# A change to a kernel

A Trainium2 kernel in raw Bass. Each change is traced through the code before it is run; then its result is given, and at the end why.

## The inputs

From the reference program:

~~~python
D_MODEL = 1024
BATCH = 1
SEQ = 256
DEPTH = 2
HEAD_DIM = 64
MOBA_HEADS = (D_MODEL // 2) // HEAD_DIM
MOBA_WIDTH = MOBA_HEADS * HEAD_DIM
DIFF_HEADS = (D_MODEL // 2) // (2 * HEAD_DIM)
DIFF_V_DIM = 2 * HEAD_DIM
DIFF_WIDTH = DIFF_HEADS * DIFF_V_DIM
MIX_WIDTH = MOBA_WIDTH + DIFF_WIDTH
IN_WIDTH = 3 * MOBA_WIDTH + 3 * DIFF_WIDTH
MOBA_BLOCK = 256
MOBA_TOPK = 3
MOBA_Q_CHUNK = 64
DENSE_Q_BLOCK = 128
ROPE_THETA = 500000.0
ROPE_DIM = HEAD_DIM // 4
D_FF = -(-(8 * D_MODEL) // (3 * 256)) * 256
N_MOD = 6
EPS = 1e-6
N_MEM = 256
D_MIX = D_MODEL
SB_HEADS = 8
SB_HEAD_DIM = (D_MIX // 2) // SB_HEADS
SB_WIDTH = SB_HEADS * SB_HEAD_DIM
SB_BLOCK = 128
RET_HEADS = 4
RET_HEAD_DIM = (D_MIX // 2) // RET_HEADS
RET_WIDTH = RET_HEADS * RET_HEAD_DIM
RET_CHUNK = 128
ROPE_BASE = 10000.0
IN_COLS = 3 * SB_WIDTH + 4 * RET_WIDTH
XA_HEADS = 4
XA_HEAD_DIM = D_MODEL // XA_HEADS
PEER_HEADS = 8
PEER_NKEYS = 128
PEER_N_EXPERTS = PEER_NKEYS * PEER_NKEYS
PEER_DQ = 256
def setup_inputs(seed=0):
    out = dict(first_inputs(seed))
    for name, value in second_inputs(seed + 1).items():
        if name != "x":
            out[name + "_2"] = value
    return out
def setup_inputs(seed=0):
    import zlib
    import numpy as np
    out = dict(_drawn_inputs(seed))
    spreads = {}
    factors = {'norm_mix': 3.203,
     'moba_q_norm': 5.181,
     'moba_k_norm': 5.237,
     'moba_out_norm': 3.075,
     'diff_q_norm': 4.977,
     'diff_k_norm': 4.772,
     'diff_subln': 3.96,
     'norm_ffn': 3.014,
     'mix_norm_2': 3.706,
     'sb_norm_2': 4.706,
     'ret_norm_2': 6.039,
     'xa_norm_2': 8.0,
     'mem_norm_2': 8.0,
     'peer_norm_2': 10.475,
     'final_norm_2': 31.993}
    for name, (base, spread) in spreads.items():
        noise = np.random.default_rng([zlib.crc32(name.encode()), seed]).standard_normal(out[name].shape)
        drawn = base * np.exp(spread * noise) if base else spread * noise
        out[name] = __import__('jax').numpy.asarray(drawn.astype(out[name].dtype))
    for name, factor in factors.items():
        out[name] = (out[name] * factor).astype(out[name].dtype)
    return out
~~~

## The kernel

This version passes the check below. Parts that the changes do not touch are left out, as marked.

~~~python
import math
from contextlib import ExitStack
import numpy as np
import concourse.bass as bass
from concourse import mybir
P = 128
F32 = mybir.dt.float32
F32R = mybir.dt.float32r
U32 = mybir.dt.uint32
BF16 = mybir.dt.bfloat16
F16 = mybir.dt.float16
I32 = mybir.dt.int32
# ... lines 13 to 16 left out
D = 1024
DEPTH = 2
# ... lines 19 to 21 left out
NRAW = 3
# ... lines 23 to 31 left out
        self.sem, self.by, self.n, self.value, self.known = sem, by, 0, {}, False
    def mark(self, key):
        self.n += self.by
        if not self.known:
            self.value[key] = self.n
        return self.sem, self.by
    def at(self, key):
        return self.sem, self.value[key] if self.known else 1
    def has(self, key):
        return key in self.value
# ... lines 42 to 50 left out
    def wait_ge(self, sem, value):
        if self.past.get(sem, 0) < value:
            self.past[sem] = value
            self.e.wait_ge(sem, value)
class Banks:
    def __init__(self):
        self.where, self.held, self.turn = {}, {}, 0
    def rewind(self):
        self.held, self.turn = {}, 0
    def take(self, key, b):
        if b is None:
            b = 4 + self.turn % 4
            self.turn += 1
        before = self.held.get(b)
        self.held[b] = key
        self.where[key] = b
        return b, before
# ... lines 68 to 76 left out
def lists(a):
# ... lines 78 to 96 left out
    units = []
    ffn = []
# ... lines 99 to 115 left out
def program(nc, a, out):
    ctx = ExitStack()
    signals = []
    def signal(name, by=1):
        s = Signal(ctx.enter_context(nc.semaphore(name)), by)
        signals.append(s)
        return s
    base = 16512
    arena = ctx.enter_context(nc.sbuf_tensor("arena", [P, (229344 - base) // 4], F32))
    def at(name, off, n, dt):
        return nc.alloc_sbuf_tensor_at(name, [P, n], dt, offset=base + off)
# ... lines 127 to 138 left out
    SM = at("small", 204800, 2000, F32)
# ... lines 140 to 142 left out
    bank = [ctx.enter_context(nc.psum_tensor(f"bank{i}", [P, 512], F32)) for i in range(8)]
    banks = Banks()
    def psum(key):
        return bank[banks.where.get(key, 0)]
    def ag(o, n):
        return AG[:, o:o + n]
# ... lines 149 to 152 left out
    IDN = SM[:, 0:128]
    IOTA = SM[:, 128:256]
    TI, TJ, GHI, GLO = (at(n, 204800 + 4 * o, 512, F16).rearrange("p (n c) -> p n c", c=2)
                        for n, o in (("ti", 256), ("tj", 512), ("ghi", 768), ("glo", 1464)))
# ... lines 157 to 173 stand in the diff
    ROWG = ag(8192, 512)
    CS = ag(8704, 64)
# ... lines 176 to 178 left out
    POSF = ag(8914, 2)
    XN = ag(9216, 2048)
# ... lines 181 to 187 stand in the diff
    SBV, RV, SRG, RING, OO2, KT, VM = 15104, 16128, 17152, 18176, 21248, 23296, 25344
    QTX, PB, PTB = 8960, 13056, 14592
# ... lines 190 to 192 left out
    def gcols(l, i):
        return COLS[:, l * 64 + 24 + i * 8:l * 64 + 32 + i * 8]
# ... lines 195 to 201 stand in the diff
    order_of = {u: (main, i, NRAW) for i, u in enumerate(main)}
    order_of.update({u: (side, i, 2) for i, u in enumerate(side)})
    stages = []
    for l in range(DEPTH):
# ... lines 206 to 216 left out
    ends.update({("ffn", l): first["ffn", l] + 32 for l in range(DEPTH)})
    ends.update({("mix2", l): first["wout2", l] + 3 for l in range(DEPTH)})
    ends.update({("x", l): first["wo", l] + 3 for l in range(DEPTH)})
    ends.update({("peer", l): first["pv", l] + 63 for l in range(DEPTH)})
    chain = [("mix1", 0), ("ffn", 0), ("mix1", 1), ("ffn", 1)] + [(x, l) for l in range(DEPTH) for x in ("mix2", "x", "peer")]
# ... lines 222 to 228 stand in the diff
    d_kout = signal("k_out", 16)
    d_kvout = [signal(f"kv_out{l}", 16) for l in range(DEPTH)]
    d_kv, d_k2, d_keys = signal("kv_in", 16), signal("in_const2", 16), signal("in_keys", 16)
    d_spill = [signal(f"spill{t}", 16) for t in range(2)]
    d_back = [signal(f"back{t}", 16) for t in range(2)]
    d_out = [signal(f"out{i}", 16) for i in range(4)]
    unit, hi_read, turned, scored, valued, modsum, gated = (signal(x) for x in (
        "pe_unit", "pe_hi_read", "pe_turned", "pe_scored", "pe_valued", "pe_modsum", "pe_gated"))
    hi, took_a, squared, part_hi, a_set, a_soft = (signal(x) for x in (
        "act_hi", "act_took", "act_squared", "act_part_hi", "act_setup", "act_soft"))
    lo, took_v, part_lo, mac, v_set, normal, v_soft, roped_v, top, hot = (signal(x) for x in (
        "dve_lo", "dve_took", "dve_part_lo", "dve_mod", "dve_setup", "dve_norm", "dve_soft", "dve_rope", "dve_top",
# ... lines 241 to 247 stand in the diff
        on.wait_ge(d_raw[slot[u][1]].sem, 16 * (i // n + 1))
    def fence(on, stage):
        on.wait_ge(*lo.at(min(before[stage] + 1, total - 1)))
        if stage == ("mix2", 0):
# ... lines 252 to 264 stand in the diff
            on.wait_ge(*(p_add if i < 2 else normal).at((*stage, "x", i)))
        else:
            on.wait_ge(*took_v.at(("y", *stage, i)))
    def y_done(on, stage, i):
        on.wait_ge(*unit.at(ends[stage] if i == 3 else ("y", *stage, i)))
# ... lines 270 to 273 left out
    def region(on, l, u):
# ... lines 275 to 280 left out
        if u >= 38:
            on.wait_ge(*took_v.at(("top", l, 1)))
        if u >= 58:
            on.wait_ge(*took_v.at(("hot", l, 0, 31)))
            on.wait_ge(*gated.at((l, 0, 31)))
    def tensor(e, on):
        used = [0]
        def clear(key, b=None):
            b, held = banks.take(key, b)
            if took_a.has(held):
                on.wait_ge(*took_a.at(held))
# ... lines 292 to 304 stand in the diff
            on.wait_ge(*hi.at(k))
            return k
        def a_unit(key, H, L, ready, between=None, b=None):
            k = take()
            b = clear(key, b)
# ... lines 310 to 328 left out
            m.then_inc(*unit.mark(k))
            return k
        def b_unit(keys, H, L, half, ready, b=(None, None), between=None):
# ... lines 332 to 402 left out
        def turn_all(name, src, dg):
            on.wait_ge(*normal.at((*name, "diag")))
            for q in range(4):
                turn(name, q, src, dg)
        def first_mixer(l):
            name = ("mix1", l)
            if l == 0:
                turn_all(("m", 0), MEM, DG[1])
# ... lines 411 to 421 stand in the diff
                    b = clear(("qt", l, n, t), (n * 2 + t) % 4)
                    on.wait_ge(*roped_v.at((l, n, "rope")))
                    for c in range(4):
                        m = e.transpose(bank[b][:, c * 128:(c + 1) * 128],
# ... lines 426 to 490 left out
            def fill(f):
                if f < 4:
# ... lines 493 to 496 left out
                    b_unit([("V", l, f // 2, t) for t in range(2)], MTH, MTL, f % 2, ready, b=(2, 3),
                           between=None if l else lambda: step(f * n + 1))
# ... lines 499 to 504 left out
            for f in range(8 if l else 4):
                fill(f)
# ... lines 507 to 513 stand in the diff
            turn(name, q, ag(o, 2048), None)
        def project(name, stage, o):
            for i in range(4):
                c_unit(stage, HTH, HTL, i * 512, i == 0, i == 3, lambda: normed(on, name, i))
                if i == 1:
                    out_part(name, o, 2)
# ... lines 520 to 526 stand in the diff
            for i in range(11):
# ... lines 528 to 684 left out
        def peer(l):
# ... lines 686 to 703 left out
            def gate(half, g):
# ... lines 705 to 714 left out
            for u in range(64):
# ... lines 716 to 727 left out
                def between():
                    for g in due:
                        gate(0, g)
# ... lines 731 to 748 left out
    def scalar(e, on):
        at, used = [0], [0]
# ... lines 751 to 760 left out
        def take():
            k = used[0]
            used[0] += 1
            upto(k + 1)
            return k
        def squares(name, slot_, src, junk, ready):
            ss = ST[:, 16 * slot_:16 * slot_ + 4]
            for i in range(4):
# ... lines 769 to 771 left out
                e.activation(junk[:, (i % 2) * 512:(i % 2 + 1) * 512], src[:, i * 512:(i + 1) * 512], ACT.Square,
                             scale=1.0 / 32, accum_out=ss[:, i:i + 1]).then_inc(*squared.mark((*name, i)))
        def turn_scaled(key, scale, H, free):
            on.wait_ge(*turned.at(key))
            free()
            for k in range(2):
                c = 2 * key[-1] + k
                e.activation(H[:, c * 256:(c + 1) * 256], psum(key)[:, k * 256:(k + 1) * 256], ACT.Copy,
# ... lines 780 to 792 stand in the diff
                        e.activation(TMP[:, c * 256:(c + 1) * 256], ps[:, k * 256:(k + 1) * 256], ACT.Identity,
                                     scale=scale[:, c:c + 1], bias=bias[:, c:c + 1]).then_inc(*took_a.mark((*name, q)))
                    on.wait_ge(*took_a.at((*name, q)))
                else:
                    on.wait_ge(*took_v.at((*name, q)))
                free()
                split(HTH[:, q * 512:(q + 1) * 512], TMP[:, q * 512:(q + 1) * 512], (*name, q))
        def copy(dst, key, ready):
            ready()
            e.copy(dst, psum(key)[:, :]).then_inc(*took_a.mark(key))
# ... lines 803 to 812 left out
        def memory_key(k, i):
            key = ("K", 0, i)
            on.wait_ge(*unit.at(k))
# ... lines 816 to 820 left out
        last_h = [0]
        def first_mixer(l):
            name = ("mix1", l)
            def since():
                if l:
                    fence(on, name)
            def query(n):
                for t in range(2):
# ... lines 829 to 832 left out
                    dst = ag(QKT + n * 1024, 1024).rearrange("p (c t n) -> p c t n", c=4, t=2)[:, :, t]
                    e.activation(dst, psum(key)[:, :].rearrange("p (c n) -> p c n", c=4), ACT.Copy,
                                 scale=GQ[:, l * 4 + n:l * 4 + n + 1]).then_inc(*took_a.mark(key))
# ... lines 836 to 842 left out
            for nb in range(6):
# ... lines 844 to 850 left out
                for t in range(2):
# ... lines 852 to 860 left out
                    dst = ag((PRQ + nb * 1024 if nb < 4 else PRV + (nb - 4) * 1024) + t * 512, 512)
# ... lines 862 to 894 left out
            for i in range(16):
# ... lines 896 to 903 left out
                if i == 10:
                    head_squares(("o1", l, 0), [o[:, 0:512] for o in os], [TMP[:, 0:512], TMP[:, 512:1024]],
                                 lambda t: on.wait_ge(*took_v.at(("o", l, t))))
# ... lines 907 to 923 left out
            last_h[0] = take()
        def feed_forward(l):
            name = ("ffn", l)
# ... lines 927 to 933 stand in the diff
                    upto(k + 2)
            for i in range(11):
                k = take()
                upto(k + 2)
                on.wait_ge(*unit.at(k))
# ... lines 939 to 945 left out
                on.wait_ge(*took_v.at(("u", l, i)))
                if i >= 2:
                    on.wait_ge(*unit.at(down_of(l, i - 2)))
# ... lines 949 to 953 left out
        def second_mixer(l):
            name = ("mix2", l)
            def since():
# ... lines 957 to 978 left out
            for i in range(14):
# ... lines 980 to 982 left out
                if i < 4:
                    key = ("f", l, i)
                    e.activation(ag((SBQ, SBK)[i % 2] + (i // 2) * 512, 512), psum(key)[:, :], ACT.Copy,
                                 scale=1.0 if i % 2 else 0.125).then_inc(*took_a.mark(key))
# ... lines 987 to 1021 left out
        def cross(l):
            name = ("x", l)
            def since():
# ... lines 1025 to 1069 left out
        def peer(l):
            name = ("peer", l)
            def since():
# ... lines 1073 to 1120 left out
        for i in range(3):
            memory_key(take(), i)
            if i == 0:
                on.wait_ge(*v_set.at("lam"))
                e.activation(ST[:, 32:36], ST[:, 32:36], ACT.Exp).then_inc(*a_set.mark("lam"))
            if i == 1:
                squares(("mix1", 0), 0, XA, XN[:, 0:1024], lambda i: on.wait_ge(*d_x[i // 2].at(0)))
# ... lines 1128 to 1135 left out
    def vector(e, on):
        at, used = [0], [0]
        def upto(k):
            while at[0] < len(units) and (k >= total or at[0] <= place_of[k]):
                u = at[0]
                at[0] += 1
                if units[u][0] == "w":
                    j = number[u]
                    on.wait_ge(*hi.at(j))
                    if j >= NSP:
                        on.wait_ge(*unit.at(j - NSP))
# ... lines 1147 to 1175 stand in the diff
            upto(k + 1)
            return k
        def inverse(name, slot_):
            c = 16 * slot_
# ... lines 1180 to 1187 stand in the diff
            for i in range(2):
                e.tensor_scalar(DG[slot_][:, i * 128:(i + 1) * 128], IDN, ST[:, 16 * slot_ + 6 + i:16 * slot_ + 7 + i],
                                None, ALU.mult).then_inc(*normal.mark((*name, "diag")))
        def rest(key, scale, H, L):
            ps = psum(key)
            on.wait_ge(*took_a.at(key))
            for k in range(2):
                c = 2 * key[-1] + k
                sl = slice(c * 256, (c + 1) * 256)
                e.scalar_tensor_tensor(L[:, sl], ps[:, k * 256:(k + 1) * 256], scale[:, c:c + 1], H[:, sl].bitcast(F32),
                                       ALU.mult, ALU.subtract).then_inc(*took_v.mark(key))
# ... lines 1199 to 1211 stand in the diff
                        e.tensor_scalar(TMP[:, c * 256:(c + 1) * 256], psum(key)[:, k * 256:(k + 1) * 256],
                                        scale[:, c:c + 1], bias[:, c:c + 1], ALU.mult, ALU.add).then_inc(
                                            *took_v.mark(key))
                sl = slice(q * 512, (q + 1) * 512)
                split(HTL[:, sl], TMP[:, sl], HTH[:, sl], key)
        def add(stage, gate):
            late = []
            for i in range(4):
                key = ("y", *stage, i)
                xs = ag((i // 2) * 1024 + (i % 2) * 512, 512)
                y_done(on, stage, i)
                if gate is None:
# ... lines 1224 to 1230 stand in the diff
                xs = ag(1024 + (i % 2) * 512, 512)
                on.wait_ge(*took_v.at(("y", *stage, i)))
                e.tensor_tensor(xs, TMP[:, i * 512:(i + 1) * 512], xs, ALU.add).then_inc(*normal.mark((*stage, "x", i)))
        def head_sums(name, sqs, n, d, col):
            ss = ST[:, col:col + 2 * n]
            for t in range(2):
                on.wait_ge(*a_soft.at((*name, "sq", t)))
                e.tensor_reduce(ss[:, t * n:(t + 1) * n], sqs[t].rearrange("p (n d) -> p n d", n=n), X,
                                ALU.add).then_inc(*normal.mark((*name, "ss", t)))
            on.wait_ge(*normal.at((*name, "ss", 1)))
            e.tensor_scalar(ss, ss, 1.0 / d, EPS, ALU.mult, ALU.add).then_inc(*normal.mark((*name, "mean square")))
        def head_scale(name, os, n, d, col):
            rs = ST[:, col + 2 * n:col + 4 * n]
            on.wait_ge(*inv.at(name))
            for t in range(2):
                o = os[t].rearrange("p (n d) -> p n d", n=n)
                e.tensor_tensor(o, o, rs[:, t * n:(t + 1) * n].unsqueeze(2).broadcast_to([P, n, d]),
                                ALU.mult).then_inc(*normal.mark((*name[:2], "scaled", name[2])))
        def maxima(key, spans, scale, st, ready):
# ... lines 1250 to 1252 left out
            for i, (c0, c1) in enumerate(spans):
                e.tensor_reduce(ST[:, st + 3 * i:st + 3 * i + 1], psum(key)[:, c0:c1], X, ALU.max).then_inc(
# ... lines 1255 to 1257 left out
            if many:
                e.tensor_tensor(m3[:, :, 1], m3[:, :, 0], scale, ALU.mult).then_inc(*v_soft.mark((*key, "nb")))
            else:
                e.tensor_scalar(m3[:, :, 1], m3[:, :, 0], -scale, None, ALU.mult).then_inc(*v_soft.mark((*key, "nb")))
# ... lines 1262 to 1265 left out
        def first_mixer(l):
            name = ("mix1", l)
            v8 = lambda x: x.rearrange("p (n d) -> p n d", n=8)
            def since():
# ... lines 1270 to 1279 stand in the diff
                rs = ST[:, c + 16:c + 32]
                q = ag(PRQ + n * 1024, 1024).rearrange("p (t n d) -> p t n d", t=2, n=8)
# ... lines 1282 to 1289 left out
                if n % 2 == 0:
                    x = 8 * n
                    e.tensor_scalar(QS[:, x:x + 16], rs, 0.125, None, ALU.mult).then_inc(*roped_v.mark((l, n, "scale")))
                    e.tensor_scalar(QN[:, x:x + 16], rs, -0.125, None, ALU.mult).then_inc(*roped_v.mark((l, n, "scale")))
# ... lines 1294 to 1363 left out
            for i in range(16):
# ... lines 1365 to 1386 left out
                    head_scale(("o1", l, 0), [o[:, 0:512] for o in os], 8, 64, 168)
                if i >= 14:
# ... lines 1389 to 1395 stand in the diff
            take()
# ... lines 1397 to 1410 stand in the diff
                    upto(k + 2)
            for i in range(11):
# ... lines 1413 to 1417 left out
                on.wait_ge(*unit.at(k))
# ... lines 1419 to 1422 left out
                e.tensor_tensor(hd, psum(("u", l, i))[:, :], ag(PR + (i % 2) * 512, 512), ALU.mult).then_inc(
                    *took_v.mark(("u", l, i)))
                sl = slice((i % 2) * 512, (i % 2 + 1) * 512)
                split(HIDL[:, sl], hd, HIDH[:, sl], ("hid", l, i))
# ... lines 1427 to 1433 stand in the diff
                fence(on, name)
            diag(name, 0, since)
# ... lines 1436 to 1446 left out
            for i in range(14):
                take()
                if 2 <= i < 10:
# ... lines 1450 to 1456 left out
                    e.scalar_tensor_tensor(w[:, 384:768], psum(key)[:, 0:384], 0.0, w[:, 0:384], ALU.max,
                                           ALU.add).then_inc(*took_v.mark(key))
# ... lines 1459 to 1496 left out
        def cross(l):
            name = ("x", l)
            def since():
# ... lines 1500 to 1518 left out
            def values(h):
                key = ("xo", l, h)
                sl = slice(h * 512, (h + 1) * 512)
# ... lines 1522 to 1596 left out
            e.tensor_scalar(u2, bp, 15, None, ALU.bitwise_and).then_inc(*top.mark((l, "col", t)))
# ... lines 1598 to 1630 left out
        def slots_turned(l, t):
# ... lines 1632 to 1634 left out
            row, col, gate = (ps[:, i * 128:(i + 1) * 128].unsqueeze(2).broadcast_to([P, 128, 2]) for i in range(3))
# ... lines 1636 to 1676 left out
        def peer(l):
# ... lines 1678 to 1711 left out
            def split_weights(v):
                if v < 64:
                    sl = slice((v % 2) * 512, (v % 2 + 1) * 512)
# ... lines 1715 to 1728 left out
        def angles():
# ... lines 1730 to 1751 left out
            e.tensor_scalar(w1, w1, -ROUND, None, ALU.add).then_inc(*done())
            for c in (C1, C2, C3):
                wait()
                e.scalar_tensor_tensor(w0, w1, -c, w0, ALU.mult, ALU.add).then_inc(*done())
            wait()
            e.tensor_scalar(v0[:, :, 0], v0[:, :, 0], math.pi / 2, None, ALU.add).then_inc(*done())
            wait()
            e.tensor_scalar(w0, w0, 3.1415925, -3.1415925, ALU.min, ALU.max).then_inc(*v_set.mark("angle"))
        def rotations():
# ... lines 1761 to 1772 left out
            for t in range(2):
                for c0, c1, d in ((0, 16, 0), (16, 24, 8), (24, 32, 0)):
# ... lines 1775 to 1781 stand in the diff
            for l in range(2):
                e.tensor_tensor(LP[:, l * 128:(l + 1) * 128].rearrange("p (a d) -> p a d", a=2), lv[:, l, :, 0],
                                lv[:, l, :, 1], ALU.mult).then_inc(*v_set.mark("lam products"))
            on.wait_ge(*v_set.at("lam products"))
            e.tensor_reduce(LS, LP.rearrange("p (a d) -> p a d", a=4), X, ALU.add).then_inc(*v_set.mark("lam"))
        def lambdas():
            on.wait_ge(*a_set.at("lam"))
            on.wait_ge(*d_cols.at(0))
            for l in range(2):
# ... lines 1791 to 1794 left out
                e.tensor_scalar(NLAM[:, l:l + 1], NLAM[:, l:l + 1], -li, None, ALU.add).then_inc(*v_set.mark("nlam"))
                c = l * 64 + 16 + 4
                e.tensor_scalar(COLS[:, c:c + 4], COLS[:, c:c + 4], 1.0 - li, None, ALU.mult).then_inc(
                    *v_set.mark("nlam"))
        e.memset(ONES, 1.0).then_inc(*v_set.mark("ones"))
# ... lines 1800 to 1807 left out
        for q in range(4):
            rest(("m", 0, q), COLS[:, 48:56], MTH, MTL)
        take()
# ... lines 1811 to 1818 stand in the diff
            first_mixer(l)
            feed_forward(l)
        for l in range(DEPTH):
# ... lines 1822 to 1827 left out
        for i in range(4):
            e.scalar_tensor_tensor(ag(7168 + i * 512, 512), ag(i * 512, 512), ST[:, 6 + i // 2:7 + i // 2],
                                   ag(6144 + (i % 2) * 512, 512), ALU.mult, ALU.mult).then_inc(*normal.mark(("out", i)))
    def gpsimd(e, on):
        def inverse(name, slot_):
            c = 16 * slot_
            on.wait_ge(*v_set.at("ones"))
            on.wait_ge(*normal.at((*name, "sum")))
            e.tensor_tensor(ST[:, c + 6:c + 8], ST[:, c + 4:c + 6], NHALF[:, 0:2], ALU.pow).then_inc(*inv.mark(name))
        def head_inverse(name, n, col):
            on.wait_ge(*normal.at((*name, "mean square")))
            e.tensor_tensor(ST[:, col + 2 * n:col + 4 * n], ST[:, col:col + 2 * n], NHALF[:, 0:2 * n],
                            ALU.pow).then_inc(*inv.mark(name))
        def add(stage):
            for i in range(2):
                xs = ag(i * 512, 512)
                on.wait_ge(*took_v.at(("y", *stage, i)))
                e.tensor_tensor(xs, TMP[:, i * 512:(i + 1) * 512], xs, ALU.add).then_inc(*p_add.mark((*stage, "x", i)))
# ... lines 1846 to 1859 left out
        def second_mixer(l):
            inverse(("mix2", l), 0)
            sinc, cosc = ag(CST + 512, 512), ag(CST, 512)
            def rotary(i):
                x1, m2 = ag(RT + (i % 2) * 1024, 512), ag(RT + (i % 2) * 1024 + 512, 512)
                dst = ag((RQ, RK)[i // 2] + (i % 2) * 512, 512)
# ... lines 1866 to 1911 left out
    def sync(e, on):
        at, used = [0], [0]
        def fetch(order, i, n):
            if i >= len(order):
                return
            u = order[i]
            if i >= n:
                x = order[i - n]
                if units[x][0] == "w":
                    on.wait_ge(*lo.at(number[x]))
                else:
                    on.wait_ge(*mac.at(units[x][2:]))
            e.dma_start(slot[u][0], units[u][1]).then_inc(*d_raw[slot[u][1]].mark(u))
        def upto(k):
            while at[0] < len(units) and (k >= total or at[0] <= place_of[k]):
# ... lines 1927 to 1943 stand in the diff
            upto(k + 1)
            return k
        def halves(dst, src, done, key):
            for t in range(2):
                e.dma_start(dst[:, t * 1024:(t + 1) * 1024], src[t * P:(t + 1) * P, :]).then_inc(*done[t].mark(key))
        def first_mixer(l):
            if l == 0:
                for _ in range(4):
                    take()
                on.wait_ge(*took_a.at(("K", 0, 3)))
# ... lines 1954 to 1970 stand in the diff
            else:
# ... lines 1972 to 1975 left out
        def feed_forward(l):
# ... lines 1977 to 1991 stand in the diff
            on.wait_ge(*d_kout.at(0))
# ... lines 1993 to 1999 left out
        def peer(l):
# ... lines 2001 to 2009 left out
            on.wait_ge(*unit.at(k - 3))
# ... lines 2011 to 2013 left out
            halves(XA, scratch, d_back, l)
# ... lines 2015 to 2027 stand in the diff
        for l in range(DEPTH):
            first_mixer(l)
            feed_forward(l)
        for l in range(DEPTH):
# ... lines 2032 to 2036 left out
        e.dma_start(ag(6144, 1024), a["gfin"].partition_broadcast(P)).then_inc(*d_gfin.mark(0))
        for i in range(4):
            on.wait_ge(*normal.at(("out", i)))
# ... lines 2040 to 2056 left out
def tables():
# ... lines 2058 to 2072 left out
    c2 = np.concatenate([cos, cos, -sin, sin, *dec, tneg, -np.ones((P, P))], 1)
    return c0.astype(np.float32), c1.astype(np.float32), c2.astype(np.float32)
def lay_out(v):
    v = {k: np.asarray(x) for k, x in v.items()}
    L = DEPTH
    asc = np.ascontiguousarray
# ... lines 2079 to 2087 left out
    c0, c1, c2 = tables()
# ... lines 2089 to 2096 left out
    def col(x):
        return x.reshape(-1, P).T
    cols = []
    for l in range(L):
        cols += [col(v["norm_mix"][l]), col(v["norm_ffn"][l]),
                 col(np.concatenate([np.tile(v["moba_out_norm"][l], 8), np.tile(v["diff_subln"][l], 4)])),
                 col(v["mix_norm_2"][l]), col(np.concatenate([v["sb_norm_2"][l], v["ret_norm_2"][l]])),
# ... lines 2104 to 2110 stand in the diff
                                                               "diff_k_norm")])
    return {
        "const0": c0, "const1": c1, "const2": c2,
# ... lines 2114 to 2119 stand in the diff
        "wq": a_form(v["xa_wq_2"]), "wo": c_form(v["xa_wo_2"]), "pwq": a_form(v["peer_wq_2"]),
        "keys": asc(v["peer_keys_2"].reshape(L, 16, P, P).transpose(0, 3, 1, 2)).reshape(L, P, UN),
        "pu": asc(v["peer_u_2"].reshape(L, P, 64, 2, 8, P).transpose(0, 2, 5, 4, 3, 1)).reshape(L, 64, P, UN),
        "pv": asc(v["peer_v_2"].reshape(L, P, 64, UN).transpose(0, 2, 1, 3)), "gfin": v["final_norm_2"],
# ... lines 2124 to 2135 left out
~~~

## The check

Each version is built for the chip and then run in the instruction-level simulator with its race detector on. The run must end, and the outputs must be finite and agree with the reference within bounds. A version can fail by a data race, a semaphore race, a deadlock, NaN or inf, wrong values, a read of memory that it has not written, or a refusal by the build. The simulator fills memory that was never written with NaN and refuses most reads of bytes that still belong to an earlier tile.

## Change 1, to the kernel above

~~~diff
--- before.py
+++ after.py
@@ -157,17 +157,16 @@
     COLS = SM[:, 1024:1152]
     CC = SM[:, 1152:1160]
     COND = SM[:, 1160:1168]
-    MODC = SM[:, 1168:1264]
-    GQ = SM[:, 1264:1272]
+    MODC = SM[:, 1168:1232]
+    GQ = SM[:, 1232:1240]
     NLAM = SM[:, 1952:1954]
-    ONES = SM[:, 1272:1274]
+    ONES = SM[:, 1240:1368]
     NHALF = SM[:, 1368:1400]
     ST = SM[:, 1400:1880]
     QS, QN = ST[:, 224:256], ST[:, 256:288]
     DG = [SM[:, 256:512], SM[:, 512:768]]
-    GR = [ag(2048 + 2048 * l, 2048) for l in range(DEPTH)]
-    MACC = {(l, c): GR[1] if (l, c) in ((0, 2), (1, 1)) else ag(6144, 2048) for l in range(DEPTH) for c in range(3)}
-    held = {(0, 1): (0, 0), (1, 0): (0, 1), (1, 1): (0, 2), (1, 2): (1, 0)}
+    GATE = [ag(2048 + 1024 * g, 1024) for g in range(2)]
+    MACC = {(l, c): ag(4096 if (l, c) in ((0, 2), (1, 1)) else 6144, 2048) for l in range(DEPTH) for c in range(3)}
     SIDE = [ag(13312, UN), ag(15360, UN)]
     XA = ag(0, 2048)
     MEM = ag(19456, 2048)
@@ -181,7 +180,7 @@
     TMP = ag(11264, 2048)
     ROPE = ag(10496, 512)
     PRQ, PRV, QKT, PR, PTR, OO = 13312, 17408, 19456, 23552, 25088, 26624
-    LAMB = ag(13312, 512)
+    LAMB = ag(21504, 512)
     XN2 = ag(2048, 2048)
     CST, DT, TN = 6144, 7168, 8704
     SBQ, SBK, RQ, RK, RT = 8960, 9984, 11008, 12032, 13056
@@ -195,7 +194,7 @@
     units = lists(a)
     place_of = [u for u, x in enumerate(units) if x[0] == "w"]
     number = {u: k for k, u in enumerate(place_of)}
-    side = [u for u, x in enumerate(units) if x[0] == "m" and x[2] == 1 and x[3] < 2]
+    side = [u for u, x in enumerate(units) if x[0] == "m" and x[2:4] in ((0, 0), (1, 0), (1, 1))]
     main = [u for u in range(len(units)) if u not in set(side)]
     slot = {u: (RAW[:, i % NRAW * UN:(i % NRAW + 1) * UN], i % NRAW, i // NRAW) for i, u in enumerate(main)}
     slot.update({u: (SIDE[i % 2], NRAW + i % 2, i // 2) for i, u in enumerate(side)})
@@ -222,7 +221,7 @@
     before = {x: ends[y] for x, y in zip(chain[1:] + ["end"], chain)}
     d_const, d_cols, d_c1, d_pos, d_rowg, d_lam, d_gfin = (
         signal(f"in_{x}", 16) for x in ("const", "cols", "c1", "pos", "rowg", "lam", "gfin"))
-    d_gout, d_gate = signal("gate_out", 16), signal("gate_in", 16)
+    d_gate = [signal(f"in_gate{g}", 16) for g in range(2)]
     d_x = [signal(f"in_x{t}", 16) for t in range(2)]
     d_mem = [signal(f"in_mem{t}", 16) for t in range(2)]
     d_raw = [signal(f"in_raw{i}", 16) for i in range(NRAW + 2)]
@@ -241,7 +240,6 @@
         "dve_hot"))
     inv, p_add, p_keep, p_mul = (signal(x) for x in ("pool_inverse", "pool_add", "pool_keep", "pool_mul"))
     kv_scratch = [nc.dram_tensor(f"kvs{l}", [P, 4096], F32, kind="Internal").ap() for l in range(DEPTH)]
-    gate_rows = nc.dram_tensor("gs", [2 * DEPTH, D], F32, kind="Internal").ap()
     scratch = nc.dram_tensor("xs", [2 * P, D], F32, kind="Internal").ap()
     def landed(on, u):
         _, i, n = order_of[u]
@@ -252,13 +250,9 @@
             on.wait_ge(*d_kvout[1].at(1))
     def normed(on, name, q):
         on.wait_ge(*(part_lo if name[0] in ("mix1", "ffn") else took_v).at((*name, q)))
-    def shifts(l, c):
-        o = l * 48 + (0 if c == 0 else 24)
+    def shifts(l, part):
+        o = l * 32 + part * 16
         return MODC[:, o:o + 8], MODC[:, o + 8:o + 16]
-    def moved(on, l, c):
-        if c:
-            on.wait_ge(*took_v.at(("mc", l, 1)))
-        on.wait_ge(*took_v.at(("mc", l, c)))
     prior = dict(zip(chain[1:], chain))
     def added(on, stage, i):
         if stage[0] in ("mix1", "ffn"):
@@ -292,13 +286,26 @@
             if took_v.has(held):
                 on.wait_ge(*took_v.at(held))
             return b
-        def modulation(l, c):
-            on.wait_ge(*mac.at((l, c, 7)))
+        def modulation(l, part, b=None):
+            if part == 0:
+                sums = [MACC[l, 0][:, q * 128:(q + 1) * 128] for q in range(16)]
+                on.wait_ge(*mac.at((l, 0, 7)))
+            else:
+                sums = [MACC[l, 1][:, (8 + q) * 128:(9 + q) * 128] for q in range(8)]
+                sums += [MACC[l, 2][:, q * 128:(q + 1) * 128] for q in range(8)]
+                on.wait_ge(*mac.at((l, 1, 7)))
+                on.wait_ge(*mac.at((l, 2, 7)))
             on.wait_ge(*v_set.at("ones"))
-            b = clear(("mc", l, c), None if l or c else 0)
+            b = clear(("mc", l, part), b)
             for q in range(16):
-                m = e.matmul(bank[b][:, q:q + 1], MACC[l, c][:, q * 128:(q + 1) * 128], ONES[:, 0:1], start=True, stop=True)
-            m.then_inc(*modsum.mark((l, c)))
+                m = e.matmul(bank[b][:, q:q + 1], sums[q], ONES[:, 0:1], start=True, stop=True)
+            m.then_inc(*modsum.mark((l, part)))
+        def gate_row(l, g):
+            on.wait_ge(*mac.at((l, 1 + g, 7)))
+            for q in range(2):
+                b = clear(("mg", l, g, q))
+                e.matmul(bank[b][:, :], ONES, MACC[l, 1 + g][:, g * 1024 + q * 512:g * 1024 + (q + 1) * 512], start=True,
+                         stop=True).then_inc(*modsum.mark((l, "gate", g, q)))
         def take():
             k = used[0]
             used[0] += 1
@@ -411,11 +418,11 @@
                 for i in range(3):
                     a_unit(("K", 0, i), MTH, MTL, lambda q: normed(on, ("m", 0), q))
                 turn_all(name, XA, DG[0])
-                modulation(0, 0)
+                modulation(0, 0, 0)
                 a_unit(("K", 0, 3), MTH, MTL, lambda q: normed(on, ("m", 0), q))
             else:
                 modulation(1, 0)
-                modulation(1, 1)
+                gate_row(1, 0)
                 turn_all(name, XA, DG[0])
             def turn_query(n):
                 for t in range(2):
@@ -507,7 +514,7 @@
             for i in range(16 if l else 11, 16):
                 step(i)
             if l == 0:
-                modulation(0, 1)
+                gate_row(0, 0)
             project(("o1", l), ("mix1", l), OO)
         def out_part(name, o, q):
             on.wait_ge(*normal.at((*name, "scaled", q // 2)))
@@ -520,7 +527,8 @@
                     out_part(name, o, 3)
         def feed_forward(l):
             name = ("ffn", l)
-            modulation(l, 2)
+            modulation(l, 1)
+            gate_row(l, 1)
             turn_all(name, XA, DG[0])
             def down(i):
                 c_unit(name, HIDH, HIDL, (i % 2) * 512, i == 0, i == 10, lambda: on.wait_ge(*part_lo.at(("hid", l, i))))
@@ -780,13 +788,13 @@
                              scale=scale[:, c:c + 1]).then_inc(*took_a.mark(key))
         def split(dst, src, key):
             e.activation(dst, src, ACT.Copy).then_inc(*part_hi.mark(key))
-        def turn_moved(name, l, c2, free):
-            bias, scale = shifts(l, c2)
+        def turn_moved(name, l, part, free):
+            bias, scale = shifts(l, part)
             for q in range(4):
                 if q % 2:
                     ps = psum((*name, q))
                     on.wait_ge(*turned.at((*name, q)))
-                    moved(on, l, c2)
+                    on.wait_ge(*took_v.at(("mc", l, part)))
                     free()
                     for k in range(2):
                         c = 2 * q + k
@@ -927,7 +935,7 @@
             def since():
                 fence(on, name)
             squares(name, 0, XA, XN[:, 0:1024], lambda i: (since(), added(on, prior[name], i)))
-            turn_moved(name, l, 2, lambda: on.wait_ge(*unit.at(last_h[0])))
+            turn_moved(name, l, 1, lambda: on.wait_ge(*unit.at(last_h[0])))
             def down(i):
                 k = take()
                 if i < 10:
@@ -1147,29 +1155,35 @@
                     e.tensor_tensor(wlo(j), slot[u][0], whi(j).bitcast(F32), ALU.subtract).then_inc(*lo.mark(j))
                 else:
                     modulate(u, *units[u][2:])
+        reused = {(0, 1): (0, 0), (1, 0): (0, 1), (1, 1): (0, "gate", 1, 1), (1, 2): (1, 0)}
         def modulate(u, l, c, k):
             r, co = slot[u][0], COND[:, k:k + 1]
             landed(on, u)
             if k == 0:
                 on.wait_ge(*a_set.at("cond"))
-                if (l, c) in held:
-                    on.wait_ge(*modsum.at(held[l, c]))
+                if (l, c) in reused:
+                    on.wait_ge(*modsum.at(reused[l, c]))
                 e.tensor_scalar(MACC[l, c], r, co, None, ALU.mult).then_inc(*mac.mark((l, c, k)))
                 return
             on.wait_ge(*mac.at((l, c, k - 1)))
             e.scalar_tensor_tensor(MACC[l, c], r, co, MACC[l, c], ALU.mult, ALU.add).then_inc(*mac.mark((l, c, k)))
-        def columns(l, c):
-            key = ("mc", l, c)
-            dst = MODC[:, l * 48 + c * 16:l * 48 + c * 16 + 16]
-            on.wait_ge(*modsum.at((l, c)))
+        def columns(l, part):
+            key = ("mc", l, part)
+            dst = MODC[:, l * 32 + part * 16:l * 32 + part * 16 + 16]
+            on.wait_ge(*modsum.at((l, part)))
             on.wait_ge(*d_cols.at(0))
-            e.tensor_tensor(dst, psum(key)[:, 0:16], dst, ALU.add).then_inc(
-                *(took_v.mark(key) if c == 1 else normal.mark(key)))
-            if c != 1:
-                g = COLS[:, l * 64 + 4 * c:l * 64 + 4 * c + 8]
-                scale = shifts(l, c)[1]
-                on.wait_ge(*normal.at(key))
-                e.scalar_tensor_tensor(scale, scale, 1.0, g, ALU.add, ALU.mult).then_inc(*took_v.mark(key))
+            e.tensor_tensor(dst, psum(key)[:, 0:16], dst, ALU.add).then_inc(*normal.mark(key))
+            g = COLS[:, l * 64 + 8 * part:l * 64 + 8 * part + 8]
+            scale = shifts(l, part)[1]
+            on.wait_ge(*normal.at(key))
+            e.scalar_tensor_tensor(scale, scale, 1.0, g, ALU.add, ALU.mult).then_inc(*took_v.mark(key))
+        def gate_row(l, g):
+            on.wait_ge(*d_gate[g].at(l))
+            for q in range(2):
+                key = ("mg", l, g, q)
+                sl = slice(q * 512, (q + 1) * 512)
+                on.wait_ge(*modsum.at((l, "gate", g, q)))
+                e.tensor_tensor(GATE[g][:, sl], psum(key)[:, :], GATE[g][:, sl], ALU.add).then_inc(*took_v.mark(key))
         def take():
             k = used[0]
             used[0] += 1
@@ -1180,8 +1194,9 @@
             on.wait_ge(*squared.at((*name, 3)))
             e.scalar_tensor_tensor(ST[:, c + 4:c + 6], ST[:, c:c + 4:2], EPS, ST[:, c + 1:c + 4:2], ALU.add,
                                    ALU.add).then_inc(*normal.mark((*name, "sum")))
-        def diag(name, slot_, free):
+        def diag(name, slot_, free, between=lambda: None):
             inverse(name, slot_)
+            between()
             on.wait_ge(*inv.at(name))
             on.wait_ge(*d_const.at(0))
             free()
@@ -1199,13 +1214,13 @@
         def split(dst, src, high, key):
             on.wait_ge(*part_hi.at(key))
             e.tensor_tensor(dst, src, high.bitcast(F32), ALU.subtract).then_inc(*part_lo.mark(key))
-        def turn_moved(name, l, c2, free):
-            bias, scale = shifts(l, c2)
+        def turn_moved(name, l, part, free):
+            bias, scale = shifts(l, part)
             for q in range(4):
                 key = (*name, q)
                 if q % 2 == 0:
                     on.wait_ge(*turned.at(key))
-                    moved(on, l, c2)
+                    on.wait_ge(*took_v.at(("mc", l, part)))
                     free()
                     for k in range(2):
                         c = 2 * q + k
@@ -1224,7 +1239,7 @@
                     e.tensor_tensor(xs, psum(key)[:, :], xs, ALU.add).then_inc(*took_v.mark(key))
                     continue
                 l, c, g = gate
-                on.wait_ge(*d_gate.at((l, c)))
+                on.wait_ge(*took_v.at(("mg", l, c, 1)))
                 e.tensor_tensor(TMP[:, i * 512:(i + 1) * 512], psum(key)[:, :], g[:, (i % 2) * 512:(i % 2 + 1) * 512],
                                 ALU.mult).then_inc(*took_v.mark(key))
             for i in (2, 3) if gate is not None else ():
@@ -1270,10 +1285,9 @@
                 if l:
                     fence(on, name)
             if l:
-                diag(name, 0, since)
-            columns(l, 0)
-            if l:
-                columns(1, 1)
+                diag(name, 0, since, lambda: (columns(l, 0), gate_row(l, 0)))
+            else:
+                columns(l, 0)
             turn_moved(name, l, 0, lambda: None)
             def rope(n):
                 c = 40 + 32 * (n % 2)
@@ -1389,7 +1403,7 @@
                     out_parts(("o1", l), l, (i - 14,))
             head_sums(("o1", l, 1), [TMP[:, 1024:1536], TMP[:, 1536:2048]], 4, 128, 200)
             if l == 0:
-                columns(0, 1)
+                gate_row(0, 0)
             upto(used[0] + 1)
             head_scale(("o1", l, 1), [o[:, 512:1024] for o in os], 4, 128, 200)
             take()
@@ -1397,14 +1411,13 @@
             out_parts(("o1", l), l, (2, 3))
             take()
             take()
-            add(name, (l, 0, GR[l][:, 0:1024]))
+            add(name, (l, 0, GATE[0]))
         def feed_forward(l):
             name = ("ffn", l)
             def since():
                 fence(on, name)
-            diag(name, 0, since)
-            columns(l, 2)
-            turn_moved(name, l, 2, lambda: None)
+            diag(name, 0, since, lambda: (columns(l, 1), gate_row(l, 1)))
+            turn_moved(name, l, 1, lambda: None)
             def down(i):
                 k = take()
                 if i < 10:
@@ -1427,7 +1440,7 @@
                 if i:
                     down(i - 1)
             down(10)
-            add(name, (l, 1, GR[l][:, 1024:2048]))
+            add(name, (l, 1, GATE[1]))
         def second_mixer(l):
             name = ("mix2", l)
             def since():
@@ -1775,7 +1788,7 @@
                     e.tensor_tensor(table[:, :, t, c0:c1], g[:, :, d:d + c1 - c0],
                                     cs[:, t, c0:c1].unsqueeze(1).broadcast_to([P, 8, c1 - c0]), ALU.mult).then_inc(
                                         *v_set.mark("rope"))
-        LP, LS = ag(13824, 256), ST[:, 32:36]
+        LP, LS = ag(22016, 256), ST[:, 32:36]
         def lambda_sums():
             lv = LAMB.rearrange("p (l a b d) -> p l a b d", l=2, a=2, b=2)
             on.wait_ge(*d_lam.at(0))
@@ -1811,8 +1824,8 @@
         lambda_sums()
         take()
         rotations()
+        diag(("mix1", 0), 0, lambda: None)
         take()
-        diag(("mix1", 0), 0, lambda: None)
         take()
         lambdas()
         for l in range(DEPTH):
@@ -1927,17 +1940,10 @@
                 u = at[0]
                 at[0] += 1
                 order, i, n = order_of[u]
-                fetch(order, i + n, n)
-        def gate_out(l, c):
-            g = l * 48 + (16 if c == 1 else 40)
-            on.wait_ge(*took_v.at(("mc", l, c)))
-            e.dma_start(gate_rows[2 * l + c - 1].rearrange("(q p) -> p q", p=P), MODC[:, g:g + 8],
-                        allow_slow_non_contiguous=True).then_inc(
-                *d_gout.mark((l, c)))
-        def gate_in(l, c):
-            on.wait_ge(*d_gout.at((l, c)))
-            e.dma_start(GR[l][:, (c - 1) * 1024:c * 1024], gate_rows[2 * l + c - 1].partition_broadcast(P)).then_inc(
-                *d_gate.mark((l, c - 1)))
+                if order is main or i not in (6, 7):
+                    fetch(order, i + n, n)
+        def gate_bias(l, g):
+            e.dma_start(GATE[g], a["bgate"][l, g].partition_broadcast(P)).then_inc(*d_gate[g].mark(l))
         def take():
             k = used[0]
             used[0] += 1
@@ -1954,17 +1960,13 @@
                 e.dma_start(kv_scratch[0][:, 0:2048], ag(OO, 2048)).then_inc(*d_kout.mark(0))
             for i in range(20 if l else 16):
                 take()
-                if l and i == 3:
-                    gate_out(1, 1)
-                if l and i == 6:
-                    gate_in(1, 1)
+                if i == 8:
+                    if l:
+                        on.wait_ge(*took_v.at(("y", "ffn", 0, 3)))
+                    gate_bias(l, l)
             upto(used[0] + 1)
             take()
-            if l == 0:
-                gate_out(0, 1)
-            take()
-            if l == 0:
-                gate_in(0, 1)
+            take()
             if l:
                 on.wait_ge(*took_a.at(("K", l, 3)))
                 e.dma_start(kv_scratch[l], ag(PRQ, 4096)).then_inc(*d_kvout[l].mark(l))
@@ -1977,15 +1979,14 @@
             if l == 0:
                 fence(on, ("ffn", l))
                 on.wait_ge(*d_kvout[0].at(0))
-                fetch(side, 0, 2)
-                fetch(side, 1, 2)
+                fetch(side, 8, 2)
+                fetch(side, 9, 2)
+                gate_bias(0, 1)
+                on.wait_ge(*took_v.at(("y", "mix1", 0, 3)))
+                gate_bias(1, 0)
                 halves(MEM, a["mem"], d_mem, 1)
             for i in range(33):
                 upto(take() + 2)
-                if i == 3:
-                    gate_out(l, 2)
-                if i == 6:
-                    gate_in(l, 2)
         def second_mixer(l):
             fence(on, ("mix2", l))
             e.dma_start(ag(CST, 2816), a["const2"]).then_inc(*d_k2.mark(l))
@@ -2015,13 +2016,16 @@
             for _ in range(57):
                 take()
         e.dma_start(SM[:, 0:256], a["const0"]).then_inc(*d_const.mark(0))
-        e.dma_start(SM[:, 1024:1272], a["cols"]).then_inc(*d_cols.mark(0))
+        e.dma_start(SM[:, 1024:1240], a["cols"]).then_inc(*d_cols.mark(0))
         e.dma_start(ag(8768, 136), a["const1"]).then_inc(*d_c1.mark(0))
         e.dma_start(POSI.bitcast(I32), a["pos"]).then_inc(*d_pos.mark(0))
         halves(MEM, a["mem"], d_mem, 0)
-        for i in range(NRAW):
-            fetch(main, i, NRAW)
+        fetch(side, 0, 2)
+        fetch(main, 0, NRAW)
+        fetch(side, 1, 2)
+        fetch(main, 1, NRAW)
         halves(XA, a["x"], d_x, 0)
+        fetch(main, 2, NRAW)
         e.dma_start(LAMB, a["lam"].partition_broadcast(P)).then_inc(*d_lam.mark(0))
         e.dma_start(ROWG, a["rowg"].partition_broadcast(P)).then_inc(*d_rowg.mark(0))
         upto(0)
@@ -2104,7 +2108,7 @@
                  col(v["xa_norm_2"][l]), col(v["mem_norm_2"][l]), col(v["peer_norm_2"][l])]
     bias = v["b_mod"].reshape(L, 6, 1024)
     cols += [col(v["c"].reshape(-1)), np.zeros((P, 8), np.float32)]
-    cols += [col(bias[l, i]) for l in range(L) for i in range(6)]
+    cols += [col(bias[l, i]) for l in range(L) for i in (0, 1, 3, 4)]
     cols += [np.tile(np.concatenate([np.ones(16, np.float32), v[n][l][16:]]), 2)[:, None] for l in range(L)
              for n in ("moba_q_norm", "moba_k_norm", "diff_q_norm", "diff_k_norm")]
     rowg = np.concatenate([v[n][l] for l in range(L) for n in ("moba_q_norm", "moba_k_norm", "diff_q_norm",
@@ -2114,6 +2118,7 @@
         "cols": asc(np.concatenate(cols, 1)), "rowg": rowg,
         "lam": asc(v["diff_lambda"].reshape(-1)),
         "x": asc(v["x"][0]), "mem": asc(v["mem_2"][0]), "pos": asc(v["positions"][0].reshape(2, P).T),
+        "bgate": asc(bias[:, [2, 5]]),
         "wmod": asc(v["w_mod"].reshape(L, 8, P, 3, UN).transpose(0, 3, 1, 2, 4)),
         "win": b_form(w), "wout": c_form(v["w_out"]), "wgate": a_form(v["w_gate"]), "wup": a_form(v["w_up"]),
         "wdown": c_form(v["w_down"]), "win2": win2, "wout2": c_form(v["w_out_2"]), "wkv": wkv,
~~~

### Trace

1. The hunks in order.
- SM: MODC shrinks to 1168:1232, GQ moves to 1232:1240, ONES becomes 1240:1368 (128 columns). GATE[0], GATE[1] are ag 2048..3072 and 3072..4096; MACC sits at 4096 or 6144.
- LAMB moves to ag 21504, LP to 22016.
- `side` becomes chunks (0,0), (1,0), (1,1).
- `d_gout` goes; `d_gate` becomes two semaphores; `gate_rows` goes.
- `shifts` is indexed by `part`; `moved` goes.
- PE: `modulation(l, part, b)` and a new `gate_row` with two rotating banks; three call sites change.
- ACT: `turn_moved` takes a part.
- DVE: `reused`, `columns`, `gate_row`, `diag(between)`, `add` waits on "mg"; the `diag` of ("mix1", 0) is earlier.
- Sync: the fetch of side 8 and 9 is postponed; `gate_bias` replaces `gate_out`/`gate_in`; the first DMAs are reordered.
- Host: bias columns (0,1,3,4) and a new input `bgate`.

2. Constant columns. The columns are 128 + 8 + 8 + 2*4*8 = 64 + 8 = 216, and `SM[:, 1024:1240]` is 216 wide. MODC starts at 1024+144 = 1168 and GQ at 1232, in list order. ONES ends at 1368, where NHALF starts. `e.memset(ONES, 1.0)` fills the wider view before `v_set.at("ones")` is met. This closes.

3. Are the modulation chunks still matched to their biases? Chunk c holds parts 2c and 2c+1: c=0 is shift and scale, c=1 is gate and second shift, c=2 is second scale and second gate. Part 1 takes `MACC[l, 1][:, (8 + q) * 128:...]` and then the first half of `MACC[l, 2]`: shift 3, scale 4. The bias columns are (0,1,3,4). The weight `COLS[:, l * 64 + 8 * part...]` gives 0 and 8, norm_mix and norm_ffn. The gates are the first half of c=1 and the second half of c=2: `g * 1024` gives 0 and 1024. `bias[:, [2, 5]]` matches.

4. Is the new matmul legal? `e.matmul(bank[b][:, :], ONES, MACC[...])` has a 128x128 stationary operand and a 128x512 moving operand, both F32, and writes 512 fp32, one whole bank; the Trainium skill's page on PSUM puts the limit there. Every output row is the sum over partitions, so the gate comes already broadcast. DVE then takes one PSUM input and one SBUF input, which is allowed.

5. MACC reuse. At 6144 the order is (0,0), (0,1), (1,0), (1,2); at 4096 it is (0,2), (1,1).
- (0,1) waits modsum (0,0), its only reader.
- (1,0) waits modsum (0,1), the later reader of (0,1) on PE; gate_row(0,0) is earlier. Matmuls complete in program order by the skill's TensorE page.
- (1,1) waits (0,"gate",1,1), the last reader of (0,2).
- (1,2) waits (1,0), marked by `modulation(1, 0)`.
The keys agree with `modsum.mark((l, "gate", g, q))`.

6. Can the later mark of (0,1) deadlock DVE? It is now marked at the start of PE's ffn(0). In the passing code the first (1,0) fetch stood behind `fence(on, ("ffn", l))`, that is, lo(before+1). So (1,0,0) must lie later in the list than that weight, and DVE meets it only after ffn(0)'s `columns(l, 1)`. No circle.

7. Side slots. Chunk (0,0) is side 0..7, in ag 13312..17408. Fetches 0 and 1 are issued at the start; passing side i waits `mac` of i and fetches i+2. At i = 6 and 7 nothing is fetched, so PRQ (13312..) is not overwritten in mix1(0). PRQ is written after a win unit, whose input needs modulation(0,0), which waits mac (0,0,7): the SIDE reads are over. ffn(0) fetches 8 and 9; `landed` for side 8 asks 16*(4+1) = 80, the fifth fetch of that slot. Sides 22 and 23 ask for 24 and 25, which return.

8. LAMB at 21504..22016 with LP to 22272. MEM ends at 21504. QKT covers 21504 from n=2, but those copies follow rope work that DVE issues after `lambda_sums`, and they are reached through semaphores from it. It closes.

9. The early `diag`. It needs the squares, which ACT issues after memory_key 1. DVE's two takes have split weights up to index 2, enough for K1, and ACT's take of k=1 has produced hi(2). x is loaded before main 2 without a wait. Closed.

10. GATE lifetimes.
- GATE[0]: `gate_bias(0,0)` at i=8; DVE adds after d_gate[0] >= 16; add(mix1,0) reads. `gate_bias(1,0)` comes after `took_v.at(("y", "mix1", 0, 3))`, the last read; value 32.
- GATE[1]: `gate_bias(0,1)` in ffn(0), first use; `gate_bias(1,1)` after y ffn 0 3.
Each increment is consumed before the next is issued, so no count is ambiguous. `add` waits ("mg", l, c, 1); q=0 is counted before it on the same semaphore.

11. Sync waits in ffn(0). gate_bias(0,1) comes after the fence, d_kvout[0] and mac (0,0,6) and (0,0,7), none of which depends on ffn. The wait for y mix1 0 3 depends on DVE's add, which needs no weight past lo(before+1), already passed by the fence. Weight fetches stall briefly, but there is no circle.

12. PE banks. In ffn, mc, mg0 and mg1 take banks t, t+1, t+2; the turns take t+3, t, t+1, t+2. `clear` waits took_v of mc and mg, and DVE does these in `between`, before the diag that PE's turn_all awaits. PE marks modsum before turn_all. In mix1(0), gate_row's two banks hold keys that DVE's loop to i=15, or ACT, has released; out parts 2 and 3 are not yet issued. In mix1(1) the order is the same as in ffn. Closed as far as the printed lines go.

13. What reuses GATE afterwards? XN2 = ag(2048, 2048) in mix2 overlaps GATE[1], which add(ffn,1) reads late; formerly that gate lay at 5120. The fence for mix2 is met before the add, since `down(10)` takes lo(before+1). Does an XN2 write pass that add? mix2's ACT squares lines are left out. In the printed stages the junk is the first 1024 columns only (`XN[:, 0:1024]`); the same form on XN2 would be 2048..3072, GATE[0], already dead after mix1(1). A junk in the upper half would be a race, since squares i=0 waits only the x 0 addition. Undecided by printed lines, with the pattern favouring safety.

14. Host. `bgate` is read as `a["bgate"][l, g].partition_broadcast(P)`, shape [2,2,1024], 1024 per row into a 1024-wide tile. How inputs are declared from the dictionary is left out.

15. Weighing. No certain fault is found. The riskiest access is the XN2 overlap with GATE[1] (possible race); next comes the reuse of GATE[1] itself, closed by `on.wait_ge(*took_v.at(("y", "ffn", 0, 3)))`. The forecast is a pass, with a data race as the likeliest failure.

Verdict before the run: it passes the check (chance of passing: 77 in 100).

### Result

The version passed the check. It also gave the right result on a Trainium2 chip.

## Why change 1 passed

A near version failed with a semaphore race:

~~~text
SemaphoreRace: DVE (I-4994) waits for semaphore $107 in_gate >= 32, which can be met by SP (I-192) (incremented it to 32) and also by SP (I-194) (incremented it to 48): on hardware the wait may pass after either.
~~~

From that version to this one:

~~~diff
--- before.py
+++ after.py
@@ -222,5 +222,5 @@
     d_const, d_cols, d_c1, d_pos, d_rowg, d_lam, d_gfin = (
         signal(f"in_{x}", 16) for x in ("const", "cols", "c1", "pos", "rowg", "lam", "gfin"))
-    d_gate = signal("in_gate", 16)
+    d_gate = [signal(f"in_gate{g}", 16) for g in range(2)]
     d_x = [signal(f"in_x{t}", 16) for t in range(2)]
     d_mem = [signal(f"in_mem{t}", 16) for t in range(2)]
@@ -1179,5 +1179,5 @@
             e.scalar_tensor_tensor(scale, scale, 1.0, g, ALU.add, ALU.mult).then_inc(*took_v.mark(key))
         def gate_row(l, g):
-            on.wait_ge(*d_gate.at((l, g)))
+            on.wait_ge(*d_gate[g].at(l))
             for q in range(2):
                 key = ("mg", l, g, q)
@@ -1944,5 +1944,5 @@
                     fetch(order, i + n, n)
         def gate_bias(l, g):
-            e.dma_start(GATE[g], a["bgate"][l, g].partition_broadcast(P)).then_inc(*d_gate.mark((l, g)))
+            e.dma_start(GATE[g], a["bgate"][l, g].partition_broadcast(P)).then_inc(*d_gate[g].mark(l))
         def take():
             k = used[0]
~~~

The easiest place to break is the gate-bias loads. Inside `feed_forward(0)` sync issues `gate_bias(0, 1)`, waits only for `took_v.at(("y", "mix1", 0, 3))`, and issues `gate_bias(1, 0)`. That wait says nothing about DVE's later wait in `gate_row(0, 1)`.

In the near version all loads share `in_gate`: `gate_bias(0, 0)` brings 16, `gate_bias(0, 1)` 32, `gate_bias(1, 0)` 48. DVE's wait for 32 is that of `gate_row(0, 1)`, the only DVE line that waits for the count of the second load, and the two SP increments are those last two loads; the message names exactly 32 and 48. With both in flight, the wait may pass before GATE[1] has landed.

The line `d_gate = [signal(f"in_gate{g}", 16) for g in range(2)]` separates them. On in_gate0 the second load waits for the add that follows `gate_row(0, 0)`; on in_gate1 it waits for `took_v.at(("y", "ffn", 0, 3))`, which follows `gate_row(0, 1)`. Each semaphore therefore has one load in flight and the counts 16, then 32. The rule comes from the message, and the Trainium skill's DMA page gives the same one for two DMAs in flight on one semaphore.

The trace in hindsight. The forecast was right. Step 10 decided it: "Each increment is consumed before the next is issued" holds for each of the two semaphores, and is what the near version lacked, though the trace did not single out the pair `gate_bias(0, 1)` and `gate_bias(1, 0)`.

One false count, in step 1: "three call sites change". PE changes four: `modulation(0, 0, 0)`, `gate_row(1, 0)`, `gate_row(0, 0)`, and `modulation(l, 1)` with `gate_row(l, 1)`.

Step 12 rested on left-out lines for `turn` and the out parts. Step 13 left the overlap of XN2 with GATE[1] open and guessed from a pattern; step 14 left the input declarations unseen. The pass settles that the simulator finds no race there and that the build takes `bgate`.

To carry over. When DMA loads of several buffers are moved so that two can be in flight, check for each wait that no later load on its semaphore can be issued before either that wait has passed or the loads that it counts have completed; otherwise give each buffer its own semaphore.
